# A change to a kernel

A Trainium2 kernel in raw Bass. Each change is traced through the code before it is run; then its result is given, and at the end why.

## The inputs

From the reference program:

~~~python
D_MODEL = 1024
BATCH = 1
SEQ = 256
DEPTH = 2
MIX_WIDTH = D_MODEL
N_MIXERS = 4
GROUP_WIDTH = MIX_WIDTH // N_MIXERS
BLOCK = 128
ROPE_THETA = 500000.0
NEG_INF = -1e30
EPS = 1e-6
DIFF_HEADS = 4
DIFF_DV = GROUP_WIDTH // DIFF_HEADS
DIFF_DK = DIFF_DV // 2
DIFF_ROPE = DIFF_DK // 4
MLA_HEADS = 4
MLA_NOPE = GROUP_WIDTH // MLA_HEADS
MLA_ROPE = MLA_NOPE // 2
MLA_V = GROUP_WIDTH // MLA_HEADS
MLA_Q_LORA = GROUP_WIDTH
MLA_KV_LORA = GROUP_WIDTH // 2
SGU_GROUPS = 4
SGU_CHUNK = 128
SGU_GROUP_DIM = GROUP_WIDTH // SGU_GROUPS
DIL_HEADS = 4
DIL_HD = GROUP_WIDTH // DIL_HEADS
DIL_ROPE = DIL_HD // 4
DIL_BRANCHES = ((128, 1), (512, 4), (2048, 16))
PEER_HEADS = 8
PEER_TOPK = 16
N_KEYS = 128
N_EXPERTS = N_KEYS * N_KEYS
PEER_DQ = 128
PEER_CHUNK = 128
A_QK = DIFF_HEADS * 2 * DIFF_DK
A_V = DIFF_HEADS * DIFF_DV
IN_WIDTH = sum(IN_SPLIT_SIZES)
kernel_name = 'hybrid_parallel_heads_peer'
_drawn_inputs = setup_inputs
def setup_inputs(seed: int = 0) -> dict:
    key = jax.random.key(seed)
    ks = jax.random.split(key, 24)
    def nrm(k, shape, scale):
        return jax.random.normal(k, shape, jnp.float32) * scale
    def gain(k, shape):
        return 1.0 + 0.02 * jax.random.normal(k, shape, jnp.float32)
    L = DEPTH
    return {
        'x': nrm(ks[0], (BATCH, SEQ, D_MODEL), 1.0),
        'w_in': nrm(ks[1], (L, D_MODEL, IN_WIDTH), D_MODEL ** -0.5),
        'w_out': nrm(ks[2], (L, MIX_WIDTH, D_MODEL), MIX_WIDTH ** -0.5),
        'norm_mix': gain(ks[3], (L, D_MODEL)),
        'norm_ffn': gain(ks[4], (L, D_MODEL)),
        'diff_lambda': nrm(ks[5], (L, 4, DIFF_DK), 0.1),
        'diff_head_norm': gain(ks[6], (L, A_V)),
        'mla_q_norm': gain(ks[7], (L, MLA_Q_LORA)),
        'mla_kv_norm': gain(ks[8], (L, MLA_KV_LORA)),
        'mla_w_uq': nrm(ks[9], (L, MLA_Q_LORA, MLA_HEADS * (MLA_NOPE + MLA_ROPE)), MLA_Q_LORA ** -0.5),
        'mla_w_ukv': nrm(ks[10], (L, MLA_KV_LORA, MLA_HEADS * (MLA_NOPE + MLA_V)), MLA_KV_LORA ** -0.5),
        'mla_out_norm': gain(ks[11], (L, GROUP_WIDTH)),
        'sgu_v_norm': gain(ks[12], (L, GROUP_WIDTH)),
        'sgu_w': nrm(ks[13], (L, SGU_GROUPS, SGU_CHUNK, SGU_CHUNK), SGU_CHUNK ** -0.5),
        'sgu_b': gain(ks[14], (L, SGU_GROUPS, SGU_CHUNK)),
        'sgu_out_norm': gain(ks[15], (L, GROUP_WIDTH)),
        'dil_out_norm': gain(ks[16], (L, GROUP_WIDTH)),
        'peer_w_q': nrm(ks[17], (L, D_MODEL, PEER_HEADS * PEER_DQ), D_MODEL ** -0.5),
        'peer_sub_keys': nrm(ks[18], (L, 2, N_KEYS, PEER_DQ // 2), (PEER_DQ // 2) ** -0.5),
        'peer_u': nrm(ks[19], (L, N_EXPERTS, D_MODEL), D_MODEL ** -0.5),
        'peer_v': nrm(ks[20], (L, N_EXPERTS, D_MODEL), PEER_HEADS ** -0.5),
        'final_norm': gain(ks[21], (D_MODEL,)),
    }
def setup_inputs(seed=0):
    import zlib
    import numpy as np
    out = dict(_drawn_inputs(seed))
    spreads = {}
    factors = {'diff_head_norm': 36.256,
     'mla_q_norm': 3.21,
     'mla_out_norm': 29.964,
     'sgu_v_norm': 100.371,
     'sgu_b': 72.81,
     'sgu_out_norm': 30.063,
     'dil_out_norm': 28.299,
     'final_norm': 20.578,
     'norm_ffn': 15.313}
    for name, (base, spread) in spreads.items():
        noise = np.random.default_rng([zlib.crc32(name.encode()), seed]).standard_normal(out[name].shape)
        drawn = base * np.exp(spread * noise) if base else spread * noise
        out[name] = __import__('jax').numpy.asarray(drawn.astype(out[name].dtype))
    for name, factor in factors.items():
        out[name] = (out[name] * factor).astype(out[name].dtype)
    return out
~~~

## The kernel

This version passes the check below. Parts that the changes do not touch are left out, as marked.

~~~python
import math
from contextlib import ExitStack
import numpy as np
import concourse.bass as bass
from concourse import mybir
def bass_hybrid_trunk_peer(
    nc: bass.Bass,
    x_in: bass.AP,
    w_in: bass.AP,
    w_out: bass.AP,
    w_q: bass.AP,
    columns: bass.AP,
    rows: bass.AP,
    ffn_gains: bass.AP,
    layer_consts: bass.AP,
    w_uq: bass.AP,
    w_ukv: bass.AP,
    sgu_wt: bass.AP,
    keys_t: bass.AP,
    experts_u: bass.AP,
    experts_v: bass.AP,
    final_gain: bass.AP,
    masks: bass.AP,
    rope: bass.AP,
    triangle: bass.AP,
    identity: bass.AP,
    out: bass.AP,
):
# ... lines 29 to 33 left out
    P = 128
    L = w_in.shape[0]
    D = x_in.shape[1]
    T = x_in.shape[0] // P
    S = x_in.shape[0]
    KC = D // P
    IN_W = w_in.shape[2]
    CH = 512
    EPS = 1e-6
    GROUP = D // 4
    Z_AQ, Z_AV, Z_CQ, Z_KPE, Z_U, Z_V, Z_DQ, Z_DV = 0, 512, 768, 1152, 1184, 1440, 1696, 2208
    C_MIX, C_QKV, C_OUT, C_SGUB, NCOL = 0, 8, 11, 19, 23
    R_SGU, R_LAM, NROW = 0, GROUP, GROUP + 128
    HEADS = 4
    MQ = 96
    PH, TOPK, NKEY = 8, 16, 128
# ... lines 50 to 59 stand in the diff
    MIX_AT = {"diff": 0, "mla": GROUP, "dil": 3 * GROUP}
    ROW_TILES = {"diff": 4, "dil": 2, "mla": 1}
    def keys(t):
        return P * (t + 1)
    def score_maps(g, t):
        r, per = ROW_TILES[g], min(MAPS[g] // ROW_TILES[g], CH // keys(t))
        return [list(range(i + n * per * r, MAPS[g], r))[:per] for n in range(MAPS[g] // r // per) for i in range(r)]
# ... lines 67 to 72 left out
    def s_jobs(t):
        def turn(g):
            return [("turn", g, n) for n in range(t + 1)]
        jobs = [("z", c) for c in range(NW)] + [("qkT", "diff"), ("mq",), ("mkv",), ("qkT", "dil")] + turn("diff")
# ... lines 77 to 79 left out
    POWERS = {"mix_in": (0, 1), "latent": (1, 2), "gate": (3, 1), "mixed": (4, 7), "ffn": (11, 1), "final": (12, 2)}
    POWER_AT = {name: n for n, name in enumerate(POWERS)}
    ctx = ExitStack()
    with ctx:
        def sb(name, shape, dt=fp32):
            return ctx.enter_context(nc.sbuf_tensor(name, shape, dt))
        taken = []
        def sem(name):
            s = ctx.enter_context(nc.semaphore(name))
            taken.append(s)
            return s
        x = sb("x", [P, T, D])
        wide = sb("wide", [P, T, D])
        hT = sb("hT", [P, KC, P])
        z = sb("z", [P, IN_W])
        ring = sb("ring", [P, W_SLOTS, KC, WC])
        w_kept = sb("w_kept", [P, 4, KC, CH])
        gathered = sb("gathered", [P, SLOTS, D])
# ... lines 98 to 100 left out
        values = {g: sb(f"values_{g}", [P, T, GROUP]) for g in GROUPS}
# ... lines 102 to 112 left out
        mask_sb = sb("mask_sb", [P, 2, 3 * P])
        rope_sb = sb("rope_sb", [P, 2, T, 28])
        tri_sb = sb("tri_sb", [P, P])
        id_sb = sb("id_sb", [P, P])
# ... lines 117 to 131 left out
        top_i = sb("top_i", [P, 2 * PH, TOPK], u32)
        expert = sb("expert", [P, T, PICKS], u32)
        index_slot = sb("index_slot", [P, SLOTS], u32)
        gate = sb("gate", [P, T, PH, TOPK])
# ... lines 136 to 141 stand in the diff
        ffn_gain = z[:, Z_V:Z_V + D]
        peer_qT = scores[:, 1, 0:D].rearrange("p (h q) -> p h q", h=PH)
        key_scores = z[:, 0:2 * PH * NKEY].rearrange("p (h n) -> p h n", n=NKEY)
        pairs = scores[:, 0, :].rearrange("p (h i j) -> p h i j", i=TOPK, j=TOPK)
# ... lines 146 to 148 left out
        key_of = flat_cT[:, 0:2 * PICKS].rearrange("p (c h k) -> p c h k", c=2, k=TOPK)
        pos_f = flat_cT[:, 2 * PICKS:3 * PICKS].rearrange("p (h k) -> p h k", k=TOPK)
        top_v = rot[:, :, :].rearrange("p i (h k) -> p (i h) k", k=TOPK)
        flat_mk = mk[:, :, :].rearrange("p h e -> p (h e)")
        best = flat_mk[:, 0:PICKS].rearrange("p (h k) -> p h k", k=TOPK)
        pos = flat_mk[:, PICKS:2 * PICKS].bitcast(u32).rearrange("p (h k) -> p h k", k=TOPK)
        flat_mq = mq[:, :, :].rearrange("p h e -> p (h e)")
# ... lines 156 to 163 stand in the diff
        row_loaded = [ctx.enter_context(nc.semaphore(f"row_loaded{i}")) for i in range(SLOTS)]
        small_loaded = sem("small_loaded")
        ffn_loaded = sem("ffn_loaded")
        chunk_loaded = [sem(f"chunk_loaded{i}") for i in range(W_SLOTS)]
        kept_loaded = [sem(f"kept_loaded{i}") for i in range(4)]
        v_filled, v_emptied = sem("v_filled"), sem("v_emptied")
        s_filled, s_emptied = sem("s_filled"), sem("s_emptied")
        squared = sem("squared")
        ms_ready = sem("ms_ready")
        rstd_ready = sem("rstd_ready")
        vector_step = sem("vector_step")
        gpsimd_step = sem("gpsimd_step")
        values_ready = sem("values_ready")
        queries_turned = sem("queries_turned")
        mk_ready = sem("mk_ready")
        h_ready = sem("h_ready")
        latents_ready = sem("latents_ready")
        lam_summed = sem("lam_summed")
        lam_exped = sem("lam_exped")
        gated = sem("gated")
        gate_normed = sem("gate_normed")
        rotated = {g: sem(f"rotated_{g}") for g in GROUPS}
        sgu_masked = sem("sgu_masked")
        masked = sem("masked")
        exped = {g: sem(f"exped_{g}") for g in GROUPS}
        combined = sem("combined")
        mix_done = sem("mix_done")
        mix_ready = sem("mix_ready")
        x_ready = sem("x_ready")
        h2_ready = sem("h2_ready")
        experts_ready = sem("experts_ready")
        shifted = sem("shifted")
        gates_exped = sem("gates_exped")
# ... lines 197 to 202 stand in the diff
            a = ap.unsqueeze(axis)
            shape = list(a.shape)
            shape[axis] = n
            return a.to_broadcast(shape)
        class Counted:
            def __init__(self, eng):
                self.eng, self.value = eng, {}
            def go(self, ins, s, n=1):
                ins.then_inc(s, n)
                self.value[id(s)] = self.value.get(id(s), 0) + n
            def link(self, ins, s):
                self.go(ins, s)
                self.eng.wait_ge(s, self.value[id(s)])
        def rounds(eng, first, n, body):
            if n == 1:
                body(first)
            elif n > 1:
                with eng.Fori(first, first + n) as g:
                    body(g)
        def step(pre, gat):
            layer, t = pre if pre else (None, None)
            g_layer, gt = gat if gat else (None, None)
            V_JOBS, S_JOBS = (v_jobs(t), s_jobs(t)) if pre else ([], [])
            V_AT = {job: n for n, job in enumerate(V_JOBS)}
            S_AT = {job: n for n, job in enumerate(S_JOBS)}
            if pre:
# ... lines 229 to 234 stand in the diff
                if not pre:
                    return
                for c in range(NW):
                    if c >= W_SLOTS:
                        sp.wait_ge(s_filled, S_AT["z", c - W_SLOTS] + 1)
                    src = w_in[one].rearrange("o (k p) n -> p (o k) n", p=P)[:, :, c * WC:(c + 1) * WC]
                    sp.dma_start(ring[:, c % W_SLOTS, :, :], src).then_inc(chunk_loaded[c % W_SLOTS], 16)
                if t == 0:
                    for c in range(4):
                        w = (w_out if c < 2 else w_q)[one].rearrange("o (k p) n -> p (o k) n", p=P)
                        sp.dma_start(w_kept[:, c, :, :], w[:, :, c % 2 * CH:(c % 2 + 1) * CH]).then_inc(kept_loaded[c], 16)
                sp.wait_ge(mix_done, 1)
                sp.dma_start(ffn_gain, ffn_gains[one].to_broadcast([P, D])).then_inc(ffn_loaded, 16)
            def scalar_program(act):
                own = Counted(act)
                taken_jobs = []
                A = nc.scalar
                def take(*job):
                    n = len(taken_jobs)
# ... lines 254 to 266 stand in the diff
                    act.dma_start(row[:, :], rows[one].to_broadcast([P, NROW])).then_inc(small_loaded, 16)
                    act.dma_start(lay[:, :], layer_consts[one].rearrange("o p n -> p (o n)")).then_inc(small_loaded, 16)
                    act.dma_start(uq_sb[:, :, :], w_uq[one].rearrange("o (k p) n -> p (o k) n", p=P)).then_inc(small_loaded, 16)
                    act.dma_start(ukv_sb[:, :], w_ukv[one].rearrange("o p n -> p (o n)")).then_inc(small_loaded, 16)
                    act.dma_start(sgu_sb[:, :, :], sgu_wt[one].rearrange("o s g t -> s (o g) t")).then_inc(small_loaded, 16)
                    act.dma_start(keys_sb[:, :], keys_t[one].rearrange("o p n -> p (o n)")).then_inc(small_loaded, 16)
                def square(src, junk, at):
                    own.link(A.activation(junk, src, ACT.Square, accum_out=sumsq[:, at:at + 1]), squared)
                square(x[:, t, :], squares, 0)
                if t == 0:
                    act.wait_ge(lam_summed, 1)
                    own.go(A.activation(lam_exp[:, :], lam_sum[:, :], ACT.Exp), lam_exped)
                def exps(g):
                    act.wait_ge(masked, GROUPS.index(g) + 1)
                    s = unit_view(g)
                    for m in range(MAPS[g]):
                        own.go(A.activation(s[:, m, :], s[:, m, :], ACT.Exp, bias=neg_max[g][:, m:m + 1],
                                            accum_out=den[g][:, m:m + 1]), exped[g])
                def turned(g):
                    flat = probsT[:, 0:HEADS * kk].rearrange("p (h k q) -> p h k q", h=HEADS, k=t + 1)
                    hn = 4 // (t + 1)
                    for n in range(t + 1):
                        bank = take("turn", g, n)
                        own.go(A.activation(flat[:, n * hn:(n + 1) * hn, :, :],
                                            bank[:, :].rearrange("p (h k q) -> p h k q", h=hn, k=t + 1), ACT.Copy), s_emptied)
                def queries_keys(g):
# ... lines 293 to 316 stand in the diff
                own.go(A.activation(mq[:, :, :].rearrange("p h e -> p (h e)"), take("mq")[:, 0:HEADS * MQ], ACT.Copy), s_emptied)
                bank = take("mkv")[:, :].rearrange("p (h e) -> p h e", h=HEADS)
                own.go(A.activation(mk[:, :, 0:64], bank[:, :, 0:64], ACT.Copy), mk_ready)
                own.go(A.activation(values["mla"][:, t, :].rearrange("p (h e) -> p h e", h=HEADS), bank[:, :, 64:128], ACT.Copy), s_emptied)
# ... lines 321 to 323 left out
                for j, dst in enumerate((qT["mla"][0:MQ, :, :], kT["mla"][0:MQ, :, q_at])):
                    bank = take("mlaT", j)[0:MQ, :].rearrange("p (b q) -> p b q", b=4)
                    own.go(A.activation(dst, bank, ACT.Copy), s_emptied)
# ... lines 327 to 331 left out
                    square(mix[:, 64 * h:64 * h + 64], scores[:, 0, 64 * h:64 * h + 64], 4 + h)
                for n in range(1, 4):
                    square(mix[:, GROUP * n:GROUP * (n + 1)], scores[:, 0, GROUP * n:GROUP * (n + 1)], 7 + n)
# ... lines 335 to 355 stand in the diff
                    n = counts[side]
# ... lines 357 to 365 stand in the diff
                    pe.wait_ge(s_emptied, S_AT[job] + 1)
                def transposes(bank, blocks, rows_out=P):
                    for n, b in enumerate(blocks):
                        last = nc.tensor.transpose(bank[0:rows_out, n * P:(n + 1) * P], b, id_sb[:, :])
                    return last
# ... lines 371 to 377 left out
                for c in range(NW):
# ... lines 379 to 381 left out
                    for k in range(KC):
                        last = nc.tensor.matmul(bank[:, 0:WC], hT[:, k, :], ring[:, c % W_SLOTS, k, :],
                                                start=(k == 0), stop=(k == KC - 1))
                    last.then_inc(s_filled, 1)
# ... lines 386 to 389 left out
                def head_views(g, m):
# ... lines 391 to 393 left out
                    dims = slice(w * (m % ROW_TILES[g]), w * (m % ROW_TILES[g]) + w)
                    return qT[g][dims, m // ROW_TILES[g], :], kT[g][dims, m // ROW_TILES[g], 0:kk]
                def score(g):
                    for n, maps in enumerate(score_maps(g, t)):
# ... lines 398 to 400 left out
                        for i, m in enumerate(maps):
                            q, k = head_views(g, m)
                            last = nc.tensor.matmul(bank[:, i * kk:(i + 1) * kk], q, k, start=True, stop=True)
                        last.then_inc(v_filled, 1)
                def turn_and_weigh(g):
# ... lines 406 to 418 left out
                    for h in range(HEADS):
                        for k in range(t + 1):
                            at = (h * (t + 1) + k) * P
                            last = nc.tensor.matmul(bank[:, 64 * h:64 * h + 64], probsT[:, at:at + P],
                                                    values[g][:, k, 64 * h:64 * h + 64], start=(k == 0), stop=(k == t))
                    last.then_inc(v_filled, 1)
# ... lines 425 to 433 left out
                for j in range(2):
                    last = nc.tensor.matmul(bank[:, 0:HEADS * MQ], cT[:, j, :], uq_sb[:, j, :], start=(j == 0), stop=(j == 1))
                last.then_inc(s_filled, 1)
                bank = fill("s", "mkv")
                nc.tensor.matmul(bank[:, :], cT[:, 2, :], ukv_sb[:, :], start=True, stop=True).then_inc(s_filled, 1)
                turn_heads("dil", Z_DQ)
# ... lines 440 to 442 left out
                for j, src in enumerate((mq, mk)):
                    bank = fill("s", "mlaT", j)
                    transposes(bank, [src[:, h, :] for h in range(HEADS)], rows_out=MQ).then_inc(s_filled, 1)
# ... lines 446 to 451 left out
                for g in range(4):
                    last = nc.tensor.matmul(bank[:, 64 * g:64 * g + 64], sgu_sb[:, g, :],
                                            z[:, Z_V + 64 * g:Z_V + 64 * g + 64], start=True, stop=True)
                last.then_inc(v_filled, 1)
# ... lines 456 to 459 left out
                for c in range(2):
                    if t == 0:
                        pe.wait_ge(kept_loaded[c], 16)
                    bank = fill("v", "proj", c)
                    v_done("mixT", 1)
# ... lines 465 to 474 stand in the diff
                        pe.wait_ge(kept_loaded[2 + j], 16)
                    for i in range(4):
                        for k in range(KC):
# ... lines 478 to 483 stand in the diff
                    for i in range(4):
                        h, half = j // 2 * 4 + i, j % 2
# ... lines 486 to 491 stand in the diff
                taken_jobs = []
                consumed = [0]
                def take(*job):
                    n = len(taken_jobs)
# ... lines 496 to 510 stand in the diff
                def weigh_gates():
# ... lines 512 to 518 stand in the diff
                    first, last = consumed[0], consumed[0] + n
                    consumed[0] = last
                    assert last <= 2 * ROUNDS
                    if first < ROUNDS:
                        rounds(dve, first, min(last, ROUNDS) - first, dots_round)
                    if first < ROUNDS <= last:
                        at_middle()
                    if last > ROUNDS:
                        start = max(first, ROUNDS)
                        rounds(dve, start - ROUNDS, last - start, sums_round)
# ... lines 529 to 535 stand in the diff
                    own.link(V.tensor_scalar(ms[:, first:first + n], src, 1.0 / width, EPS, ALU.mult, ALU.add), s)
                def stat(name, at=0, n=1):
                    first = POWERS[name][0] + at
                    return rstd[:, first:first + n]
# ... lines 540 to 543 left out
                if t == 0:
                    dve.wait_ge(small_loaded, 7 * 16)
                    lv = row[:, R_LAM:NROW].rearrange("p (a b e) -> p a b e", a=2, b=2)
                    own.link(V.tensor_tensor(lam_prod[:, :, :], lv[:, :, 0, :], lv[:, :, 1, :], ALU.mult), vector_step)
                    own.link(V.tensor_reduce(lam_sum[:, :], lam_prod[:, :, :], AX, ALU.add), lam_summed)
                    own.link(V.tensor_scalar(col[:, C_OUT:C_OUT + 2], col[:, C_OUT:C_OUT + 2], lay[:, 1:2], None, ALU.mult), vector_step)
                    dve.wait_ge(lam_exped, 1)
                    own.link(V.tensor_tensor(lam[:, :], lam_exp[:, 0:1], lam_exp[:, 1:2], ALU.subtract), vector_step)
                    own.link(V.tensor_tensor(lam[:, :], lam[:, :], lay[:, 0:1], ALU.add), vector_step)
                consume(1)
                wait_rstd("mix_in")
                own.link(V.tensor_scalar(wide[:, t, :], x[:, t, :], stat("mix_in"), None, ALU.mult), h_ready)
                def empty_with_gain(bank, dst, gains, n):
                    own.link(V.tensor_tensor(dst, bank[:, 0:n * P].rearrange("p (k q) -> p k q", k=n), bc(gains, 2, P), ALU.mult), v_emptied)
                for j in range(2):
                    empty_with_gain(take("hT", j), hT[:, 4 * j:4 * j + 4, :], col[:, C_MIX + 4 * j:C_MIX + 4 * j + 4], 4)
                consume(5)
                dve.wait_ge(squared, 3)
                mean("latent", 0, 1, sumsq[:, 1:2], 256, vector_step)
# ... lines 563 to 565 left out
                own.link(V.tensor_scalar(cn[:, 0:256], z[:, Z_CQ:Z_CQ + 256], stat("latent"), None, ALU.mult), vector_step)
                own.link(V.tensor_scalar(cn[:, 256:384], z[:, Z_CQ + 256:Z_CQ + 384], stat("latent", 1), None, ALU.mult), latents_ready)
                def mask(g):
                    s = unit_view(g)
                    m = mask_sb[:, 1 if g == "dil" else 0, t * P:t * P + kk]
                    by_row = s.rearrange("p (a r) k -> p a r k", r=ROW_TILES[g])
                    for n, maps in enumerate(score_maps(g, t)):
                        bank, per, a = take("scores", g, n), len(maps), maps[0] // ROW_TILES[g]
                        own.link(V.scalar_tensor_tensor(by_row[:, a:a + per, maps[0] % ROW_TILES[g], :],
                                                        bank[:, 0:per * kk].rearrange("p (m k) -> p m k", m=per), SCALE[g],
                                                        bc(m, 1, per), ALU.mult, ALU.add), v_emptied)
# ... lines 577 to 607 left out
                wait_rstd("gate")
                v = z[:, Z_V:Z_V + GROUP]
                own.link(V.scalar_tensor_tensor(v, v, stat("gate"), row[:, R_SGU:R_SGU + GROUP], ALU.mult, ALU.mult), gate_normed)
# ... lines 611 to 618 left out
                bank = take("sgu")
                for g in range(4):
                    at = 64 * g
                    own.link(V.scalar_tensor_tensor(mix[:, 2 * GROUP + at:2 * GROUP + at + 64], bank[:, at:at + 64],
                                                    col[:, C_SGUB + g:C_SGUB + g + 1], z[:, Z_U + at:Z_U + at + 64],
                                                    ALU.add, ALU.mult), v_emptied if g == 3 else vector_step)
# ... lines 625 to 630 left out
                mean("mixed", 0, 4, sumsq[:, 4:8], 64, vector_step)
# ... lines 632 to 635 left out
                own.link(V.tensor_tensor(a, a, bc(stat("mixed", 0, 4), 2, 64), ALU.mult), vector_step)
                b = mix[:, GROUP:D].rearrange("p (h e) -> p h e", h=3)
                own.link(V.tensor_tensor(b, b, bc(stat("mixed", 4, 3), 2, GROUP), ALU.mult), mix_ready)
                for j in range(2):
                    empty_with_gain(take("mixT", j), hT[:, 4 * j:4 * j + 4, :], col[:, C_OUT + 4 * j:C_OUT + 4 * j + 4], 4)
                consume(1)
                for c in range(2):
                    bank = take("proj", c)
                    part = x[:, t, c * CH:(c + 1) * CH]
                    own.link(V.tensor_tensor(part, part, bank[:, :], ALU.add), v_emptied)
                own.link(V.tensor_copy(signal[:, 2:3], sumsq[:, 0:1]), x_ready)
                consume(1)
                dve.wait_ge(squared, 12)
                dve.wait_ge(ffn_loaded, 16)
                mean("ffn", 0, 1, sumsq[:, 11:12], D, ms_ready)
                consume(1)
# ... lines 652 to 675 stand in the diff
                own.link(V.tensor_scalar(pos_hi, pos, 4, None, ALU.logical_shift_right), vector_step)
                own.link(V.tensor_copy(pos_hi_f, pos_hi), vector_step)
                own.link(V.tensor_scalar(pos, pos, TOPK - 1, None, ALU.bitwise_and), vector_step)
                own.link(V.tensor_copy(pos_f, pos), vector_step)
                hk = onehot.rearrange("p h k i -> p (h k) i")
                for c, which in enumerate((pos_hi_f, pos_f)):
                    w = which.rearrange("p h k -> p (h k)")
                    own.link(V.tensor_tensor(hk, bc(iota16[:, :], 1, PICKS), bc(w, 2, TOPK), ALU.is_equal), vector_step)
                    own.link(V.tensor_tensor(onehot, onehot, bc(tf[:, :, c, :], 2, TOPK), ALU.mult), vector_step)
                    own.link(V.tensor_reduce(key_of[:, c, :, :].rearrange("p h k -> p (h k)"), hk, AX, ALU.add), vector_step)
# ... lines 686 to 688 left out
                own.link(V.scalar_tensor_tensor(expert_f, k0, float(NKEY), k1, ALU.mult, ALU.add), vector_step)
                own.link(V.tensor_scalar(expert[:, t, :], expert_f, lay[:, 2:3], None, ALU.add), vector_step)
                dve.wait_ge(gates_exped, 1)
                own.link(V.tensor_reduce(gate_sum[:, :], gate[:, t, :, :], AX, ALU.add), vector_step)
                own.link(V.reciprocal(gate_sum[:, :], gate_sum[:, :]), vector_step)
# ... lines 694 to 705 stand in the diff
                        return
                    for half, table in enumerate((experts_u, experts_v)):
                        first = max(issued[0], half * ROUNDS)
                        n = min(last, (half + 1) * ROUNDS) - first
# ... lines 710 to 716 stand in the diff
                                G.sem_inc(gather_turn, 1)
                                G.indirect_dma_start(gathered[:, b, :], None, table,
                                                     bass.IndirectOffsetOnAxis(ap=index_slot[:, b:b + 1], axis=0)).then_inc(row_loaded[b], 16)
                        rounds(pool, first - half * ROUNDS, n, gather_round)
                    issued[0] = last
                if not pre:
                    issue_until(2 * ROUNDS)
                    return
                def power(name):
                    first, n = POWERS[name]
                    pool.wait_ge(ms_ready, POWER_AT[name] + 1)
                    own.link(G.tensor_tensor(rstd[:, first:first + n], ms[:, first:first + n], half_neg[:, 0:n], ALU.pow), rstd_ready)
                def rotate(view, n, half, at, done):
                    cos = bc(rope_sb[:, 0, t, at:at + half], 1, n)
                    sin = bc(rope_sb[:, 1, t, at:at + half], 1, n)
                    low, high = view[:, :, 0:half], view[:, :, half:2 * half]
                    part = [rot[:, i, 0:n * half].rearrange("p (n e) -> p n e", n=n) for i in range(4)]
                    own.go(G.tensor_tensor(part[0], low, cos, ALU.mult), gpsimd_step)
                    own.go(G.tensor_tensor(part[1], high, sin, ALU.mult), gpsimd_step)
                    own.go(G.tensor_tensor(part[2], high, cos, ALU.mult), gpsimd_step)
                    own.link(G.tensor_tensor(part[3], low, sin, ALU.mult), gpsimd_step)
                    own.go(G.tensor_tensor(low, part[0], part[1], ALU.subtract), gpsimd_step)
                    own.link(G.tensor_tensor(high, part[2], part[3], ALU.add), done)
                    pool.wait_ge(gpsimd_step, own.value[id(gpsimd_step)])
                issue_until(1)
                power("mix_in")
                if t == 0:
# ... lines 744 to 750 stand in the diff
                rotate(z[:, Z_KPE:Z_KPE + 32].rearrange("p (n e) -> p n e", n=1), 1, 16, 12, gpsimd_step)
                issue_until(8)
                pool.wait_ge(s_emptied, S_AT["z", NW - 1] + 1)
                rotate(z[:, Z_DQ:Z_DQ + 512].rearrange("p (n e) -> p n e", e=64), 8, 8, 4, rotated["dil"])
                issue_until(9)
                power("gate")
                pool.wait_ge(s_emptied, S_AT["mq",] + 1)
                rotate(mq[:, :, 64:MQ], HEADS, 16, 12, gpsimd_step)
                pool.wait_ge(mk_ready, 1)
                own.link(G.tensor_copy(mk[:, :, 64:MQ], bc(z[:, Z_KPE:Z_KPE + 32], 1, HEADS)), rotated["mla"])
# ... lines 761 to 764 left out
                issue_until(2 * ROUNDS)
# ... lines 766 to 784 left out
        with nc.Block() as block:
            @block.sync
            def _(sp):
                sp.dma_start(x[:, :, :], x_in.rearrange("(t p) d -> p t d", p=P)).then_inc(const_loaded, 16)
                sp.dma_start(mask_sb[:, :, :], masks).then_inc(const_loaded, 16)
                sp.dma_start(rope_sb[:, :, :, :], rope).then_inc(const_loaded, 16)
                sp.dma_start(tri_sb[:, :], triangle).then_inc(const_loaded, 16)
                sp.dma_start(id_sb[:, :], identity).then_inc(const_loaded, 16)
# ... lines 793 to 803 stand in the diff
            step((layer + 1, 0), (layer, 1))
        step((L - 1, 1), (L - 1, 0))
        step(None, (L - 1, 1))
        final_sum, final_row = ctx.enter_context(nc.semaphore("final_sum")), ctx.enter_context(nc.semaphore("final_row"))
        final_ms, final_rstd = ctx.enter_context(nc.semaphore("final_ms")), ctx.enter_context(nc.semaphore("final_rstd"))
        final_out = ctx.enter_context(nc.semaphore("final_out"))
        first = POWERS["final"][0]
        with nc.Block() as block:
            @block.sync
            def _(sp):
                gain = final_gain.rearrange("(o n) -> o n", o=1).to_broadcast([P, D])
                sp.dma_start(z[:, 0:D], gain).then_inc(final_row, 16)
                for t in range(T):
                    sp.wait_ge(final_out, t + 1)
                    sp.dma_start(out[t * P:(t + 1) * P, :], wide[:, t, :]).then_inc(stored, 16)
                sp.wait_ge(stored, 16 * T)
            @block.scalar
            def _(act):
                for t in range(T):
                    nc.scalar.activation(gathered[:, t, :], x[:, t, :], ACT.Square, accum_out=sumsq[:, t:t + 1]).then_inc(final_sum, 1)
            @block.gpsimd
            def _(pool):
                pool.wait_ge(final_ms, 1)
                nc.gpsimd.tensor_tensor(rstd[:, first:first + T], ms[:, first:first + T], half_neg[:, 0:T], ALU.pow).then_inc(final_rstd, 1)
            @block.vector
            def _(dve):
                dve.wait_ge(final_sum, T)
                nc.vector.tensor_scalar(ms[:, first:first + T], sumsq[:, 0:T], 1.0 / D, EPS, ALU.mult, ALU.add).then_inc(final_ms, 1)
                dve.wait_ge(final_rstd, 1)
                dve.wait_ge(final_row, 16)
                for t in range(T):
                    nc.vector.scalar_tensor_tensor(wide[:, t, :], x[:, t, :], rstd[:, first + t:first + t + 1], z[:, 0:D],
                                                   ALU.mult, ALU.mult).then_inc(final_out, 1)
def shape_constants(seq):
    P, T = 128, seq // 128
# ... lines 839 to 841 left out
    count = np.zeros((seq, 256))
# ... lines 843 to 846 left out
    masks = np.stack([causal, dilated]).reshape(2, T, P, 256).transpose(2, 0, 1, 3)
    masks = np.concatenate([masks[:, :, t, 0:P * (t + 1)] for t in range(T)], 2)
# ... lines 849 to 858 left out
def kernel(x, w_in, w_out, norm_mix, norm_ffn, diff_lambda, diff_head_norm, mla_q_norm, mla_kv_norm,
# ... lines 860 to 863 left out
    A = np.asarray
# ... lines 865 to 895 left out
~~~

## The check

Each version is built for the chip and then run in the instruction-level simulator with its race detector on. The run must end, and the outputs must be finite and agree with the reference within bounds. A version can fail by a data race, a semaphore race, a deadlock, NaN or inf, wrong values, a read of memory that it has not written, or a refusal by the build. The simulator fills memory that was never written with NaN and refuses most reads of bytes that still belong to an earlier tile.

## Change 1, to the kernel above

~~~diff
--- before.py
+++ after.py
@@ -50,10 +50,14 @@
     PICKS = PH * TOPK
     SLOTS = 8
     ROUNDS = PICKS // SLOTS
-    NW = 7
+    NW = 8
     WC = IN_W // NW
     W_SLOTS = 2
     LOWEST = -3.0e38
+    PE_SLOTS = list(range(1, SLOTS, 2))
+    DVE_SLOTS = list(range(0, SLOTS, 2))
+    HALF = SLOTS // 2
+    BANKS = 3
     GROUPS = ("diff", "dil", "mla")
     MAPS = {"diff": 8, "dil": 4, "mla": 4}
     SCALE = {"diff": 32 ** -0.5, "dil": 64 ** -0.5, "mla": MQ ** -0.5}
@@ -136,6 +140,8 @@
         gate_sum = sb("gate_sum", [P, PH])
         dots = sb("dots", [P, PICKS])
         weights = sb("weights", [P, PICKS])
+        diag = sb("diag", [P, HALF, P])
+        zeros = sb("zeros", [P, P])
         squares = scores[:, 1, 0:D]
         score_of = {"diff": scores[:, 0, :], "dil": scores[:, 1, 0:D], "mla": scores[:, 1, D:2 * D]}
         probsT = z[:, 0:HEADS * T * P]
@@ -156,8 +162,9 @@
         pos_hi_f = flat_mq[:, 0:PICKS].rearrange("p (h k) -> p h k", k=TOPK)
         expert_f = flat_mq[:, PICKS:2 * PICKS]
         pos_hi = flat_mq[:, 2 * PICKS:3 * PICKS].bitcast(u32).rearrange("p (h k) -> p h k", k=TOPK)
-        v_bank = [ctx.enter_context(nc.psum_tensor(f"v_bank{i}", [P, CH], fp32)) for i in range(4)]
-        s_bank = [ctx.enter_context(nc.psum_tensor(f"s_bank{i}", [P, CH], fp32)) for i in range(4)]
+        v_bank = [ctx.enter_context(nc.psum_tensor(f"v_bank{i}", [P, CH], fp32)) for i in range(BANKS)]
+        s_bank = [ctx.enter_context(nc.psum_tensor(f"s_bank{i}", [P, CH], fp32)) for i in range(BANKS)]
+        pe_sum = [ctx.enter_context(nc.psum_tensor(f"pe_sum{i}", [P, CH], fp32)) for i in range(2)]
         const_loaded = ctx.enter_context(nc.semaphore("const_loaded"))
         const_made = ctx.enter_context(nc.semaphore("const_made"))
         stored = ctx.enter_context(nc.semaphore("stored"))
@@ -197,6 +204,10 @@
         index_copied = sem("index_copied")
         gather_turn = sem("gather_turn")
         slots_free = sem("slots_free")
+        pe_slots_free = sem("pe_slots_free")
+        diag_turn = sem("diag_turn")
+        diag_made = sem("diag_made")
+        weights_ready = sem("weights_ready")
         dots_done = sem("dots_done")
         dots_gelud = sem("dots_gelud")
         def bc(ap, axis, n):
@@ -229,6 +240,8 @@
                 one = slice(layer, layer + 1) if isinstance(layer, int) else bass.ds(layer, 1)
                 q_at, kk = slice(t * P, (t + 1) * P), keys(t)
                 mix = wide[:, t, :]
+            def z_chunk(end):
+                return (end - 1) // WC
             def unit_view(g):
                 return score_of[g][:, 0:MAPS[g] * kk].rearrange("p (m k) -> p m k", m=MAPS[g])
             def sync_program(sp):
@@ -254,13 +267,27 @@
                     assert S_JOBS[n] == job, (S_JOBS[n], job)
                     taken_jobs.append(job)
                     act.wait_ge(s_filled, n + 1)
-                    return s_bank[n % 4]
+                    return s_bank[n % BANKS]
                 def gelu_dots():
                     if gat:
                         act.wait_ge(dots_done, 1)
                         own.go(A.activation(weights[:, :], dots[:, :], ACT.Gelu_apprx_tanh), dots_gelud)
+                made = [0]
+                def diag_round(g):
+                    for j, b in enumerate(PE_SLOTS):
+                        act.wait_ge(pe_slots_free, g * HALF + (j + 1))
+                        A.sem_inc(diag_turn, 1)
+                        A.activation(diag[:, j, :], id_sb[:, :], ACT.Copy,
+                                     scale=weights[:, bass.ds(g * SLOTS + b, 1)]).then_inc(diag_made, 1)
+                def make_diags(n):
+                    if gat:
+                        if not made[0]:
+                            act.wait_ge(weights_ready, 1)
+                        rounds(act, made[0], n, diag_round)
+                        made[0] += n
                 if not pre:
                     gelu_dots()
+                    make_diags(ROUNDS)
                     return
                 if t == 0:
                     act.dma_start(col[:, :], columns[one].rearrange("o p n -> p (o n)")).then_inc(small_loaded, 16)
@@ -293,24 +320,21 @@
                     bank = take("qkT", g)[:, :].rearrange("p (b q) -> p b q", b=4)
                     own.go(A.activation(qT[g][:, :, :], bank[:, 0:2, :], ACT.Copy), queries_turned)
                     own.go(A.activation(kT[g][:, :, q_at], bank[:, 2:4, :], ACT.Copy), s_emptied)
-                def empty_z(c):
-                    bank = take("z", c)
-                    own.go(A.activation(z[:, c * WC:(c + 1) * WC], bank[:, 0:WC], ACT.Copy), s_emptied)
-                def z_written(c):
-                    act.wait_ge(s_emptied, S_AT["z", c] + 1)
-                for c in range(4):
-                    empty_z(c)
-                z_written(3)
+                def empty_z_until(end):
+                    for c in range(emptied_z[0], z_chunk(end) + 1):
+                        bank = take("z", c)
+                        own.go(A.activation(z[:, c * WC:(c + 1) * WC], bank[:, 0:WC], ACT.Copy), s_emptied)
+                    emptied_z[0] = z_chunk(end) + 1
+                    act.wait_ge(s_emptied, S_AT["z", z_chunk(end)] + 1)
+                emptied_z = [0]
+                empty_z_until(Z_KPE)
                 square(z[:, Z_CQ:Z_CQ + 256], cn[:, 0:256], 1)
                 square(z[:, Z_CQ + 256:Z_CQ + 384], cn[:, 256:384], 2)
                 own.go(A.activation(values["diff"][:, t, :], z[:, Z_AV:Z_AV + GROUP], ACT.Copy), values_ready)
-                empty_z(4)
-                z_written(4)
+                empty_z_until(Z_DQ)
                 own.link(A.activation(z[:, Z_U:Z_U + 512], z[:, Z_U:Z_U + 512], ACT.Gelu_apprx_tanh), gated)
                 square(z[:, Z_V:Z_V + GROUP], squares[:, 0:GROUP], 3)
-                empty_z(5)
-                empty_z(6)
-                z_written(6)
+                empty_z_until(IN_W)
                 own.go(A.activation(values["dil"][:, t, :], z[:, Z_DV:Z_DV + GROUP], ACT.Copy), values_ready)
                 queries_keys("diff")
                 exps("diff")
@@ -335,21 +359,45 @@
                 act.wait_ge(x_ready, 1)
                 square(x[:, t, :], scores[:, 0, 0:D], 11)
                 gelu_dots()
+                make_diags(2)
                 for j in range(2):
                     bank = take("h2T", j)
                     own.go(A.activation(hT[:, 4 * j:4 * j + 4, :], bank[:, :].rearrange("p (k q) -> p k q", k=4), ACT.Copy), s_emptied)
                 for j in range(2):
+                    if j:
+                        make_diags(1)
                     bank = take("peerq", j)
                     own.go(A.activation(peer_qT[:, 4 * j:4 * j + 4, :], bank[:, :].rearrange("p (h q) -> p h q", h=4), ACT.Copy), s_emptied)
+                make_diags(1)
                 by_half = key_scores.rearrange("p (h c) n -> p h c n", c=2)
                 for j in range(4):
                     bank = take("keys", j)
                     h0 = j // 2 * 4
                     own.go(A.activation(by_half[:, h0:h0 + 4, j % 2, :], bank[:, :].rearrange("p (h n) -> p h n", h=4), ACT.Copy), s_emptied)
+                make_diags(8)
                 act.wait_ge(shifted, 1)
                 own.go(A.activation(gate[:, t, :, :], gate[:, t, :, :], ACT.Exp), gates_exped)
+                if gat:
+                    make_diags(ROUNDS - made[0])
             def tensor_program(pe):
+                summed = [0]
+                def sum_round(g):
+                    for j, b in enumerate(PE_SLOTS):
+                        pe.wait_ge(diag_made, g * HALF + (j + 1))
+                        pe.wait_ge(row_loaded[b], (g_layer * (2 * T * ROUNDS) + g + (2 * gt + 1) * ROUNDS) * 16 + 16)
+                        for c in range(2):
+                            last = nc.tensor.matmul(pe_sum[c][:, :], diag[:, j, :], gathered[:, b, c * CH:(c + 1) * CH],
+                                                    start=False, stop=False)
+                        last.then_inc(pe_slots_free, 1)
+                def sum_rows(n):
+                    if gat:
+                        if not summed[0]:
+                            for c in range(2):
+                                nc.tensor.matmul(pe_sum[c][:, :], zeros[:, :], x[:, gt, c * CH:(c + 1) * CH], start=True, stop=False)
+                        rounds(pe, summed[0], n, sum_round)
+                        summed[0] += n
                 if not pre:
+                    sum_rows(ROUNDS)
                     return
                 counts = {"v": 0, "s": 0}
                 def fill(side, *job):
@@ -357,9 +405,9 @@
                     jobs, emptied, bank = (V_JOBS, v_emptied, v_bank) if side == "v" else (S_JOBS, s_emptied, s_bank)
                     assert jobs[n] == job, (jobs[n], job)
                     counts[side] += 1
-                    if n >= 4:
-                        pe.wait_ge(emptied, n - 3)
-                    return bank[n % 4]
+                    if n >= BANKS:
+                        pe.wait_ge(emptied, n + 1 - BANKS)
+                    return bank[n % BANKS]
                 def v_done(*job):
                     pe.wait_ge(v_emptied, V_AT[job] + 1)
                 def s_done(*job):
@@ -465,10 +513,13 @@
                     for k in range(KC):
                         last = nc.tensor.matmul(bank[:, :], hT[:, k, :], w_kept[:, c, k, :], start=(k == 0), stop=(k == KC - 1))
                     last.then_inc(v_filled, 1)
+                sum_rows(2)
                 pe.wait_ge(h2_ready, 1)
                 for j in range(2):
                     turn_wide("s", "h2T", j)
                 for j in range(2):
+                    if j:
+                        sum_rows(1)
                     bank = fill("s", "peerq", j)
                     s_done("h2T", 1)
                     if t == 0:
@@ -478,6 +529,7 @@
                             last = nc.tensor.matmul(bank[:, i * P:(i + 1) * P], w_kept[:, 2 + j, k, i * P:(i + 1) * P], hT[:, k, :],
                                                     start=(k == 0), stop=(k == KC - 1))
                     last.then_inc(s_filled, 1)
+                sum_rows(1)
                 for j in range(4):
                     bank = fill("s", "keys", j)
                     s_done("peerq", j // 2)
@@ -486,6 +538,8 @@
                         part = slice(64 * half, 64 * half + 64)
                         last = nc.tensor.matmul(bank[:, i * P:(i + 1) * P], peer_qT[part, h, :], keys_sb[part, :], start=True, stop=True)
                     last.then_inc(s_filled, 1)
+                if gat:
+                    sum_rows(ROUNDS - summed[0])
             def vector_program(dve):
                 own = Counted(dve)
                 V = nc.vector
@@ -496,15 +550,15 @@
                     assert V_JOBS[n] == job, (V_JOBS[n], job)
                     taken_jobs.append(job)
                     dve.wait_ge(v_filled, n + 1)
-                    return v_bank[n % 4]
+                    return v_bank[n % BANKS]
                 def dots_round(g):
                     for b in range(SLOTS):
                         dve.wait_ge(row_loaded[b], (g_layer * (2 * T * ROUNDS) + g + 2 * gt * ROUNDS) * 16 + 16)
                         V.scalar_tensor_tensor(gathered[:, b, :], gathered[:, b, :], 1.0, wide[:, gt, :], ALU.mult, ALU.mult,
                                                accum_out=dots[:, bass.ds(g * SLOTS + b, 1)]).then_inc(slots_free, 1)
                 def sums_round(g):
-                    for b in range(SLOTS):
-                        dve.wait_ge(slots_free, g * SLOTS + (SLOTS + PICKS + b))
+                    for j, b in enumerate(DVE_SLOTS):
+                        dve.wait_ge(slots_free, g * HALF + (SLOTS + PICKS + j))
                         dve.wait_ge(row_loaded[b], (g_layer * (2 * T * ROUNDS) + g + (2 * gt + 1) * ROUNDS) * 16 + 16)
                         V.scalar_tensor_tensor(x[:, gt, :], gathered[:, b, :], weights[:, bass.ds(g * SLOTS + b, 1)],
                                                x[:, gt, :], ALU.mult, ALU.add).then_inc(slots_free, 1)
@@ -512,7 +566,13 @@
                     dve.wait_ge(slots_free, SLOTS + PICKS)
                     own.link(V.tensor_copy(signal[:, 0:1], dots[:, 0:1]), dots_done)
                     dve.wait_ge(dots_gelud, 1)
-                    own.link(V.tensor_tensor(weights[:, :], weights[:, :], gate[:, gt, :, :].rearrange("p h k -> p (h k)"), ALU.mult), vector_step)
+                    own.link(V.tensor_tensor(weights[:, :], weights[:, :], gate[:, gt, :, :].rearrange("p h k -> p (h k)"), ALU.mult), weights_ready)
+                def add_pe_sums():
+                    dve.wait_ge(pe_slots_free, HALF + PICKS // 2)
+                    dve.wait_ge(slots_free, SLOTS + PICKS + PICKS // 2)
+                    for c in range(2):
+                        part = x[:, gt, c * CH:(c + 1) * CH]
+                        own.link(V.tensor_tensor(part, part, pe_sum[c][:, :], ALU.add), vector_step)
                 def consume(n):
                     if not gat:
                         return
@@ -529,7 +589,7 @@
                 at_middle = weigh_gates
                 if not pre:
                     consume(2 * ROUNDS)
-                    dve.wait_ge(slots_free, SLOTS + 2 * PICKS)
+                    add_pe_sums()
                     return
                 def mean(name, at, n, src, width, s):
                     first = POWERS[name][0] + at
@@ -652,24 +712,30 @@
                 wait_rstd("ffn")
                 own.link(V.scalar_tensor_tensor(wide[:, t, :], x[:, t, :], stat("ffn"), ffn_gain, ALU.mult, ALU.mult), h2_ready)
                 consume(3)
-                def top16(vals, numbers, src):
-                    for r in range(2):
-                        own.link(V.max(vals[:, 8 * r:8 * r + 8], src), vector_step)
-                        own.link(V.max_index(numbers[:, 8 * r:8 * r + 8], vals[:, 8 * r:8 * r + 8], src), vector_step)
-                        if r == 0:
-                            own.link(V.match_replace(src, vals[:, 0:8], src, LOWEST), vector_step)
+                def top16(chains):
+                    for step_ in range(5):
+                        r = step_ // 3
+                        for vals, numbers, src in chains:
+                            part = slice(8 * r, 8 * r + 8)
+                            if step_ in (0, 3):
+                                ins = V.max(vals[:, part], src)
+                            elif step_ in (1, 4):
+                                ins = V.max_index(numbers[:, part], vals[:, part], src)
+                            else:
+                                ins = V.match_replace(src, vals[:, 0:8], src, LOWEST)
+                            own.go(ins, vector_step)
+                            dve.wait_ge(vector_step, own.value[id(vector_step)] - (len(chains) - 1))
+                    dve.wait_ge(vector_step, own.value[id(vector_step)])
                 for j in range(4):
                     dve.wait_ge(s_emptied, S_AT["keys", j // 2 * 2 + 1] + 1)
-                    for i in range(4 * j, 4 * j + 4):
-                        top16(top_v[:, i, :], top_i[:, i, :], key_scores[:, i, :])
+                    top16([(top_v[:, i, :], top_i[:, i, :], key_scores[:, i, :]) for i in range(4 * j, 4 * j + 4)])
                     consume(1)
                 own.link(V.tensor_copy(top_f, top_i[:, :, :]), vector_step)
                 tv = top_v.rearrange("p (h c) k -> p h c k", c=2)
                 tf = top_f.rearrange("p (h c) k -> p h c k", c=2)
                 own.link(V.tensor_tensor(pairs, bc(tv[:, :, 0, :], 3, TOPK), bc(tv[:, :, 1, :], 2, TOPK), ALU.add), vector_step)
                 for j in range(4):
-                    for h in range(2 * j, 2 * j + 2):
-                        top16(best[:, h, :], pos[:, h, :], pairs[:, h, :, :].rearrange("p i j -> p (i j)"))
+                    top16([(best[:, h, :], pos[:, h, :], pairs[:, h, :, :].rearrange("p i j -> p (i j)")) for h in range(2 * j, 2 * j + 2)])
                     if j == 3:
                         own.link(V.tensor_tensor(gate[:, t, :, :], best, best[:, :, 0:1].to_broadcast([P, PH, TOPK]), ALU.subtract), shifted)
                     consume(1)
@@ -694,12 +760,13 @@
                 own.link(V.tensor_tensor(gate[:, t, :, :], gate[:, t, :, :], bc(gate_sum[:, :], 2, TOPK), ALU.mult), vector_step)
                 if gat:
                     consume(2 * ROUNDS - consumed[0])
-                    dve.wait_ge(slots_free, SLOTS + 2 * PICKS)
+                    add_pe_sums()
             def gpsimd_program(pool):
                 own = Counted(pool)
                 G = nc.gpsimd
                 if gat:
                     G.sem_inc(slots_free, SLOTS)
+                    G.sem_inc(pe_slots_free, HALF)
                 issued = [0]
                 def issue_until(last):
                     if not gat:
@@ -710,7 +777,13 @@
                         def gather_round(g, table=table, half=half):
                             for b in range(SLOTS):
                                 n = g * SLOTS + (half * PICKS + b)
-                                pool.wait_ge(slots_free, n + 1)
+                                if half == 0:
+                                    pool.wait_ge(slots_free, n + 1)
+                                elif b in DVE_SLOTS:
+                                    pool.wait_ge(slots_free, g * HALF + (SLOTS + PICKS - HALF + DVE_SLOTS.index(b) + 1))
+                                else:
+                                    pool.wait_ge(slots_free, PICKS + b + 1)
+                                    pool.wait_ge(pe_slots_free, g * HALF + (PE_SLOTS.index(b) + 1))
                                 G.sem_inc(gather_turn, 1)
                                 G.tensor_copy(index_slot[:, b:b + 1], expert[:, gt, bass.ds(g * SLOTS + b, 1)]).then_inc(index_copied, 1)
                                 pool.wait_ge(index_copied, n + 1)
@@ -744,7 +817,7 @@
                     pool.wait_ge(small_loaded, 7 * 16)
                     own.link(G.tensor_tensor(sgu_sb[:, :, :], sgu_sb[:, :, :], bc(tri_sb[:, :], 1, 4), ALU.mult), sgu_masked)
                 issue_until(4)
-                pool.wait_ge(s_emptied, S_AT["z", 1] + 1)
+                pool.wait_ge(s_emptied, S_AT["z", z_chunk(Z_AV)] + 1)
                 rotate(z[:, 0:512].rearrange("p (n e) -> p n e", e=32), 16, 4, 0, rotated["diff"])
                 issue_until(7)
                 power("latent")
@@ -793,11 +866,12 @@
                 sp.wait_ge(const_loaded, 5 * 16)
             @block.gpsimd
             def _(pool):
+                nc.gpsimd.memset(zeros[:, :], 0.0).then_inc(const_made, 1)
                 nc.gpsimd.memset(half_neg[:, :], -0.5).then_inc(const_made, 1)
                 nc.gpsimd.iota(iota16_i[:, :], [[1, TOPK]], base=0, channel_multiplier=0).then_inc(const_made, 1)
-                pool.wait_ge(const_made, 2)
+                pool.wait_ge(const_made, 3)
                 nc.gpsimd.tensor_copy(iota16[:, :], iota16_i[:, :]).then_inc(const_made, 1)
-                pool.wait_ge(const_made, 3)
+                pool.wait_ge(const_made, 4)
         step((0, 0), None)
         with nc.Fori(0, L - 1) as layer:
             step((layer, 1), (layer, 0))
~~~

### Trace

1. Hunks in order.
 - Constants: `NW` 7→8, `PE_SLOTS`, `DVE_SLOTS`, `HALF`, `BANKS`.
 - SBUF: `diag`, `zeros`. PSUM: `v_bank` and `s_bank` become 3 each, plus `pe_sum` with 2.
 - Semaphores: `pe_slots_free`, `diag_turn`, `diag_made`, `weights_ready`. Helper: `z_chunk`.
 - ScalarE: `take` modulo 3, `diag_round`/`make_diags`, `empty_z_until`, diag calls spread over the step.
 - TensorE: `sum_round`/`sum_rows`, `fill` with `BANKS`, sum calls spread over the step.
 - VectorE: `sums_round` on even slots, `weights_ready`, `add_pe_sums`, interleaved `top16`.
 - GpSimd: seeds `pe_slots_free`, new gather waits, rotate wait by chunk, `zeros` memset and `const_made` counts.

2. Does the projection split still cover z? `IN_W` is 2208+256 = 2464, so `WC` = 308 exactly and 8 chunks end at 2464. `empty_z_until(1152)` empties chunks 0..3 (to 1232), covering the squares on 768..1152 and K-PE to 1184. `empty_z_until(1696)` empties 4 and 5 (to 1848), covering the Gelu on 1184..1696. The last call takes 6 and 7. The diff rotate needs columns 0..511, and `z_chunk(512)` is 1 (to 616). Every moved read has its writer in front.

3. Space. Banks: 3+3+2 = 8 of 2 KiB, all of PSUM. SBUF: `diag` 2048 B plus `zeros` 512 B against a ring shrinking from 22528 to 19712 B, a net 256 B less. It fits.

4. Could three banks be overwritten early? Job 3 waits `emptied >= 1`, which is job 0 of the same bank; job n waits n-2. At t=1 the diff scores are four jobs of two maps, one row tile each; a reused bank waits for its VectorE reader, so two row tiles do not meet in one bank. The middle of the job lists is left out, so their whole cross-engine order cannot be walked.

5. `pe_slots_free`. GpSimd seeds 4, and TensorE adds one per slot. ScalarE waits `g*4+j+1`: at g=0 this is 1..4, met by the seed; at g=7, j=2 it is 31 = 4+6*4+3, the completion of round 6, slot 2; at g=15, j=3 it is 64. `diag[:, j, :]` is thus not rewritten under a matmul. `diag_made` reaches `4g+j+1` in ScalarE order. The final wait is 4+64 = 68, after the last matmul.

6. Gather waits in half 1. Odd slot b waits `slots_free >= 129+b`, exactly the dot of round 15, slot b (8+120+b+1), plus the TensorE count. Even slot index i waits `133+4g+i`: at g=0 it is 133..136, later than the needed 129+b yet reachable from dots alone; at g=1, i=0 it is 137, the first VectorE sum; at g=15, i=3 it is 196. `sums_round` waits 136+4g+j, exactly its predecessor's completion, so the read-modify-write of `x` is chained. `add_pe_sums` waits 200 = 136+64. These agree.

7. Can the early sums deadlock? `sum_rows(2)`, 1 and 1 put four TensorE rounds before the keys. Round 3 needs gather round 3, which needs VectorE sums 0..2, so 19 rounds must be consumed by the end of `consume(3)`. ScalarE's twelfth diag round before `shifted` needs TensorE round 10, hence sums 0..9, i.e. 26 consumed before VectorE waits for `gates_exped`. Part of the consume calls is left out, so the total stays unknown; no printed line contradicts the two demands.

8. `top16`. With four chains, after instruction i the wait covers i-3, and instruction i+1 depends on i-3. With two chains it covers i-1. The steps max, max_index, match_replace, max, max_index use r = 0,0,0,1,1. The tail waits for all. This closes.

9. PSUM start. `matmul(pe_sum[c], zeros, x[:, gt, ...], start=True, stop=False)` clears the bank's bits and writes zero; later ones use `start=False`. The Trainium skill's PSUM page says the first matmul of a group must clear and the rest add where bits are set. `zeros` is memset in the setup block with `const_made` raised, and `x` is finite, so the value is 0.

10. Who else touches the moving operand of that matmul? It reads `x[:, gt, :]`. VectorE's `sums_round` writes `V.scalar_tensor_tensor(x[:, gt, :], ...)` in the same step. Is the TensorE read ordered before the first such write? VectorE's trip g=0, b=0 waits `slots_free >= 136` (GpSimd seed and VectorE dots) and `row_loaded[0]` (a DMA). That DMA was issued after `slots_free >= 133`. `weights_ready` and `dots_gelud` come from VectorE and ScalarE. None of these comes from TensorE.

11. Could a later TensorE increment give the order? The start matmuls carry no `then_inc`. The first increment behind them is `last.then_inc(pe_slots_free, 1)` in `sum_round`. VectorE reads that semaphore only in `add_pe_sums`, after all sums. Gather round 0 is content with the seed 4, so slot 0 of round 0 depends on no TensorE work. Only gather round 1, slot 1 needs the first TensorE slot, and VectorE has by then written `x` in round 0.

12. Do the surrounding programs help? In the combined step TensorE issues the start matmuls after the `proj` increments, so VectorE's `v_filled` wait on `proj` precedes them and proves nothing. TensorE's next wait is `h2_ready`, also the wrong direction. In `step(None, (L - 1, 1))` TensorE has only `sum_rows(ROUNDS)` and VectorE `consume(2 * ROUNDS)`, with no edge from the start matmul to sum 0 at all. The overview page of the Trainium skill says engines run independently and only a semaphore orders them. That leaves a read of `x[:, gt, :]` and a write of the same bytes unordered, even if the dots usually give TensorE a long lead.

13. Weighing. Slot, diag, bank and chunk counts close. The consume total is unseen and leaves a small deadlock possibility. The missing edge between the start matmuls' read of `x` and VectorE's first accumulation is present in every gather step whatever the timing. The values would probably be right, since zero times either version of `x` is zero, but a race detector judges order. The forecast is a data race on `x`.

Verdict before the run: it fails with a data race (chance of passing: 27 in 100).

### Result

The version failed with a data race.

~~~text
RaceCondition: Single-core race (core 0)
WRITE(x) without proper synchronization with prior op READ(x) which is PE instruction #437, but this WRITE is only synchronized with PE instructions through #436.
Prior Instruction I-1739 :  PE Matmult out=[dt.float32@pe_sum0_set:[[512, 128], [1, 512]]] in=[dt.float32@x_set:[[2048, 128], [1, 512]], dt.float32@zeros_set:[[128, 128], [1, 128]]] start_tensor_calc=True stop_tensor_calc=False tile_size=(128, 128) tile_position=(0, 0) 
Current Instruction I-2351 : DVE TensorScalarPtr wait:S[row_loaded0]>=272 out=[dt.float32@x_set:[[2048, 128], [1, 1024]]] in=[dt.float32@gathered_set:[[8192, 128], [1, 1024]], dt.float32@weights_set:[[128, 128], [1, 1]], dt.float32@x_set:[[2048, 128], [1, 1024]]] op0=AluOpType.mult reverse0=False op1=AluOpType.add reverse1=False apply_transpose=False is_tensor_scalar_addr=False is_scalar_tensor_tensor=True is_tensor_tensor_scan=False negate_second_output=False  update:S[slots_free]++1
~~~

## Trying a fix

Steps 10 to 12 found this fault. PE #437, I-1739, is the start matmul into `pe_sum0`, reading `x[:, gt, ...]` against `zeros`; the DVE write I-2351 waits `row_loaded0` >= 272 and is synchronized only through PE #436. A constant moving operand removes the shared bytes in both banks.

~~~diff
--- before.py
+++ after.py
@@ -394,5 +394,6 @@
                         if not summed[0]:
                             for c in range(2):
-                                nc.tensor.matmul(pe_sum[c][:, :], zeros[:, :], x[:, gt, c * CH:(c + 1) * CH], start=True, stop=False)
+                                nc.tensor.matmul(pe_sum[c][:, :].rearrange("p (b q) -> p b q", b=CH // P), zeros[:, :],
+                                                 bc(zeros[:, :], 1, CH // P), start=True, stop=False)
                         rounds(pe, summed[0], n, sum_round)
                         summed[0] += n
~~~

The start matmuls now read only `zeros`, written once in the setup block, so no VectorE write of `x` can meet them. Each still covers 4 * 128 = 512 columns, clears its bank and writes zero, with no added SBUF or semaphore. New risk: the build must accept a repeated three-dimensional moving operand. The partly unseen consume order of step 7 could still hide a deadlock or another race. Chance of passing: 82 in 100.

The patched version stopped with an error in the simulator.

~~~text
RuntimeError: Attempt to read from psum tensor pe_sum0 but that data is in the middle of an accumulation group. 
~~~

### A second try, on top of the first

The first cause stood: the race on `x` is gone, and a fault that it hid shows. The message names `pe_sum0` but no instruction; among the printed lines only `add_pe_sums` reads it. Change 1 opens each bank with `start=True, stop=False` and adds through `sum_round` with `start=False, stop=False`. That is 16 rounds of 4 slots, 64 matmuls per bank, none with `stop=True`, so the group is still open at the read, and `pe_sum1` likewise. The repair tried here is to close both groups after round 15 and make VectorE wait for that. A flag in `sum_round` would sit in a `Fori` body and stop every round. One zero matmul per bank after the last round stops once and adds nothing; its increment raises the final wait from 4+64 = 68 to 69.

~~~diff
--- before.py
+++ after.py
@@ -398,4 +398,9 @@
                         rounds(pe, summed[0], n, sum_round)
                         summed[0] += n
+                        if summed[0] == ROUNDS:
+                            for c in range(2):
+                                last = nc.tensor.matmul(pe_sum[c][:, :].rearrange("p (b q) -> p b q", b=CH // P), zeros[:, :],
+                                                        bc(zeros[:, :], 1, CH // P), start=False, stop=True)
+                            last.then_inc(pe_slots_free, 1)
                 if not pre:
                     sum_rows(ROUNDS)
@@ -570,5 +575,5 @@
                     own.link(V.tensor_tensor(weights[:, :], weights[:, :], gate[:, gt, :, :].rearrange("p h k -> p (h k)"), ALU.mult), weights_ready)
                 def add_pe_sums():
-                    dve.wait_ge(pe_slots_free, HALF + PICKS // 2)
+                    dve.wait_ge(pe_slots_free, HALF + PICKS // 2 + 1)
                     dve.wait_ge(slots_free, SLOTS + PICKS + PICKS // 2)
                     for c in range(2):
~~~

Both banks are closed by a matmul that names all 512 columns and adds zero, and VectorE reads only at 69, which needs the closing increment. ScalarE and GpSimd wait for at most 64, so their slot counts stand. The operand form was already accepted. Left over are the unprinted semaphore clearing between steps and faults in combined steps that the simulator may not have reached. Chance of passing: 84 in 100.

The patched version passed the check.

The runs confirm that the start matmuls no longer race on `x` and that the simulator accepts the read of closed groups; the patched version was not run on a chip. The patch cures both faults for the check and keeps all of the change, at the cost of one closing matmul of zeros per bank in each gather step. The new operand removes the unordered read itself; the closing matmuls change no sum and only quiet the check. Both banks share the mended loops, so the printed code shows no other place to mend. The final wait of 69 was not tested apart from the closing matmuls.

## Why change 1 failed

The deciding rule is that engines run independently and need a semaphore between two accesses to the same bytes when one of them writes; the first message names a read and a write with none between them. Before the change no TensorE instruction took `x` itself as an operand in the weighted sums; VectorE made them alone.

By the code a chip's numbers would not suffer from the race: the other operand is `zeros`, so the old or the new finite `x` gives zero.

The second fault has its own rule: with matmuls issued as here, the simulator refuses a read of PSUM while its accumulation group has been started and not stopped. The PSUM page of the Trainium skill says that setting the last flag has no observable effect on hardware, and that hardware allows a synchronised read of a partial sum. The old wait for 68 already followed the last real matmul, so the sums were complete, and here too only the checker objects.

On a chip. Only the checker objects to this; by the code and the pages no harm to the result on a chip follows (not run).

The trace in hindsight. The forecast of a data race on `x` was right. Steps 10 and 11 decided it: same buffer, same pair, and no TensorE increment behind the start matmuls that VectorE waits for before sum 0.

Step 12 is false in "TensorE's next wait is `h2_ready`": `sum_round` follows first, so the next wait is `diag_made >= 1`, then `row_loaded[1]`. Neither makes VectorE wait for TensorE, so the finding stands. Step 11's "Only gather round 1, slot 1 needs the first TensorE slot" is too narrow: ScalarE's diag round 1, j=0 also waits `pe_slots_free >= 5`.

Step 9 checked how the group starts and not how it ends. It copied `stop=False` without asking which matmul stops the group, and so missed the second fault.

Step 7 rested on left-out consume calls. The failing run stopped at the race and settles nothing there. The patched version keeps those waits and ran to its end, so that deadlock doubt closes in the simulator. It has the same slot counts; only VectorE's final wait moved.

To carry over. When a multiply by zeros is added only to initialise PSUM, treat its other operand as a real read: find the next writer of those bytes on another engine and a semaphore, raised by that matmul, by a later matmul or by a drain behind it, that this writer waits for directly or through another engine. Then, because the simulator demands it of matmuls issued as here, find the matmul that stops the group before anything reads its sums; on a chip the read needs to be ordered after the last matmul whose sum it uses, and no later matmul may write the same bank and quadrant while it reads.
